# A change to a kernel

A Trainium2 kernel in raw Bass. Each change is traced through the code before it is run; then its result is given, and at the end why.

## The inputs

From the reference program:

~~~python
D_MODEL = 1024
BATCH = 1
SEQ = 256
DEPTH = 2
DA_HEADS = 4
DA_HEAD_DIM = 64
DA_QK_WIDTH = DA_HEADS * 2 * DA_HEAD_DIM
DA_WIDTH = DA_HEADS * 2 * DA_HEAD_DIM
MLA_HEADS = 8
MLA_Q_RANK = 256
MLA_KV_RANK = 128
MLA_NOPE = 64
MLA_ROPE = 32
MLA_V = 64
MLA_QK = MLA_NOPE + MLA_ROPE
MLA_WIDTH = MLA_HEADS * MLA_V
SSM_D_INNER = D_MODEL
SSM_HEAD_DIM = 64
SSM_HEADS = SSM_D_INNER // SSM_HEAD_DIM
SSM_GROUPS = 4
SSM_STATE = 128
SSM_CONV = 4
SSM_CHUNK = 128
SSM_CONV_DIM = SSM_D_INNER + 2 * SSM_GROUPS * SSM_STATE
FFN_DIM = 2816
FFN_CONV = 3
REL_BUCKETS = 32
REL_MAX_DIST = 128
ROPE_THETA = 10000.0
Q_BLOCK = 128
EPS = 1e-6
_IN_SIZES = (DA_QK_WIDTH, DA_QK_WIDTH, DA_WIDTH, MLA_Q_RANK, MLA_KV_RANK, MLA_ROPE,
             SSM_D_INNER, SSM_CONV_DIM, SSM_HEADS, 3 * D_MODEL)
IN_COLS = sum(_IN_SIZES)
_IN_OFFSETS = tuple(int(v) for v in np.cumsum(_IN_SIZES)[:-1])
f32 = jnp.float32
DEPTH_2 = 1
HEAD_DIM = 64
MIX_WIDTH = D_MODEL
A_WIDTH = A_HEADS * HEAD_DIM
def setup_inputs(seed=0):
    out = dict(first_inputs(seed))
    for name, value in second_inputs(seed + 1).items():
        if name != "x":
            out[name + "_2"] = value
    return out
def setup_inputs(seed=0):
    import zlib
    import numpy as np
    out = dict(_drawn_inputs(seed))
    spreads = {}
    factors = {'norm_mix': 3.187,
     'da_q_norm': 8.0,
     'da_k_norm': 5.042,
     'da_subln': 3.604,
     'mla_q_a_norm': 6.997,
     'mla_kv_a_norm': 5.219,
     'mla_q_norm': 5.474,
     'mla_k_norm': 8.0,
     'ssm_conv_b': 3.344,
     'ssm_norm': 2.969,
     'q_norm_g_2': 7.758,
     'k_norm_g_2': 4.533,
     'out_norm_a_g_2': 25.531,
     'out_norm_b_g_2': 25.237,
     'router_group_b_2': 33.344,
     'router_expert_b_2': 51.016,
     'final_norm_g_2': 7.548,
     'norm2_g_2': 8.0}
    for name, (base, spread) in spreads.items():
        noise = np.random.default_rng([zlib.crc32(name.encode()), seed]).standard_normal(out[name].shape)
        drawn = base * np.exp(spread * noise) if base else spread * noise
        out[name] = __import__('jax').numpy.asarray(drawn.astype(out[name].dtype))
    for name, factor in factors.items():
        out[name] = (out[name] * factor).astype(out[name].dtype)
    return out
~~~

## The kernel

This version passes the check below. Parts that the changes do not touch are left out, as marked.

~~~python
from contextlib import ExitStack
import numpy as np
import concourse.bass as bass
from concourse import mybir
F32 = mybir.dt.float32
I32 = mybir.dt.int32
ALU = mybir.AluOpType
ACT = mybir.ActivationFunctionType
AX = mybir.AxisListType.X
P = 128
D = 1024
SEQ = 256
T = SEQ // P
KT = D // P
DEPTH = 2
# ... lines 16 to 18 left out
ML_H, ML_N, ML_R, ML_V = 8, 64, 32, 64
ML_QK = ML_N + ML_R
# ... lines 21 to 143 left out
PAIR_CHUNKS = 3 * AT_ONCE
# ... lines 145 to 148 left out
UNITS = 6 * DEPTH
# ... lines 150 to 186 left out
def program(nc, a, consts, put_rows, out):
    ctx = ExitStack()
    with ctx:
        def sb(name, shape, dt=F32):
            return ctx.enter_context(nc.sbuf_tensor(name, [P] + shape, dt))[:]
        def sem(name):
            return ctx.enter_context(nc.semaphore(name))
        def bc(ap, axis, n):
            ap = ap.unsqueeze(axis)
            shape = list(ap.shape)
            shape[axis] = n
            return ap.to_broadcast(shape)
        def shaped(ap, *shape):
            if len(shape) == 1:
                return ap
            names = "abcd"[:len(shape)]
            return ap.rearrange(f"p ({' '.join(names)}) -> p {' '.join(names)}", **dict(zip(names, shape)))
# ... lines 204 to 231 left out
        yT = sb("yT", [8, SEQ])
        ysT = sb("ysT", [8, SEQ])
        kv = shaped(ysT.rearrange("p a b -> p (a b)"), T, 1024)
# ... lines 235 to 237 left out
        S = view(0, 1024)
        PT = view(1024, 8, P)
# ... lines 240 to 253 left out
        sqk = shaped(yT[:, 0:4].rearrange("p k n -> p (k n)"), T, ML_H, ML_N)
# ... lines 255 to 278 left out
        steps = [yT[:, 4 * i:4 * i + 4, :].rearrange("p h n -> p (h n)") for i in range(2)] + [view(2048 + 1024 * i, 1024) for i in range(6)]
# ... lines 280 to 301 left out
        PT2 = [shaped(yT[:, 4 * i:4 * i + 4, :].rearrange("p h n -> p (h n)"), 8, P) for i in range(2)]
# ... lines 303 to 313 left out
        xg = shaped(yT.rearrange("p h n -> p (h n)"), 2, KT, P)
# ... lines 315 to 320 left out
        sqx3 = shaped(yT.rearrange("p k n -> p (k n)"), T, D)
# ... lines 322 to 336 left out
        psums = sb("psums", [8])
        rps = sb("rps", [8])
# ... lines 339 to 351 left out
        csb = sb("csb", [T, SM_H])
        ecs = sb("ecs", [T, SM_H])
        acc = [ctx.enter_context(nc.psum_tensor(f"acc{b}", [P, 1024], F32))[:] for b in range(2)]
        aux = ctx.enter_context(nc.psum_tensor("aux", [P, 1024], F32))[:]
        aux2 = ctx.enter_context(nc.psum_tensor("aux2", [P, 512], F32))[:]
        pmod = ctx.enter_context(nc.psum_tensor("pmod", [P, 512], F32))[:]
        three_banks = [aux[:, 0:512], aux[:, 512:1024], aux2]
        ident = kc[:, K_ID:K_ID + P]
        tri = kc[:, K_TRI:K_TRI + P]
        landed = [sem(f"landed{s}") for s in range(SLOTS)]
        acc_full = [sem(f"acc_full{b}") for b in range(2)]
        acc_free = [sem(f"acc_free{b}") for b in range(2)]
        dn_done, dn_pair = sem("dn_done"), sem("dn_pair")
        part_ready = sem("part_ready")
        ada_done = sem("ada_done")
        x_in, places_in, vectors_in, rows_in, kc_in = (sem(n) for n in ("x_in", "places_in", "vectors_in", "rows_in", "kc_in"))
        step_ready, bias_full, bias_out, bias_put, bias_in = (sem(n) for n in ("step_ready", "bias_full", "bias_out", "bias_put", "bias_in"))
        early_full, early_out = sem("early_full"), sem("early_out")
        fill = sem("fill")
        c_silu, c_ready, c_in, c_wide, rope_ang, rope_done = sem("c_silu"), sem("c_ready"), sem("c_in"), sem("c_wide"), sem("rope_ang"), sem("rope_done")
        x_sq, x_ss, x_rt, h_scaled, h_ready = (sem(n) for n in ("x_sq", "x_ss", "x_rt", "h_scaled", "h_ready"))
        x_new = sem("x_new")
        al_exp, lam_arg, lam_exp = (sem(n) for n in ("al_exp", "lam_arg", "lam_exp"))
        qk_ss, qk_rt, qk_n = (sem(n) for n in ("qk_ss", "qk_rt", "qk_n"))
        qkT, qkT_out = sem("qkT"), sem("qkT_out")
# ... lines 377 to 386 stand in the diff
        dasel_ready, csT_full, csm_ready, r_full, seg_ready, seg_exp, m_ready, y_full, y_out = (
            sem(n) for n in ("dasel_ready", "csT_full", "csm_ready", "r_full", "seg_ready", "seg_exp", "m_ready", "y_full", "y_out"))
        st_full, st_out, yo_full, yo_out = (sem(n) for n in ("st_full", "st_out", "yo_full", "yo_out"))
        y_gated, y_rt, y_n, ysT_t, ysT_out, ysT_late = (sem(n) for n in ("y_gated", "y_rt", "y_n", "ysT_t", "ysT_out", "ysT_late"))
        merged_b, merged = sem("merged_b"), sem("merged")
        u_tap, u_silu, act_ready = (sem(n) for n in ("u_tap", "u_silu", "act_ready"))
        late_in, a2_n, b2_n, t2, t2_out = (sem(n) for n in ("late_in", "a2_n", "b2_n", "t2", "t2_out"))
        a2_ss, a2_rt = sem("a2_ss"), sem("a2_rt")
        on_full, on_rt, on_n, oT_t, oT_out = (sem(n) for n in ("on_full", "on_rt", "on_n", "oT_t", "oT_out"))
        h2_t, h2_out, lg_full, lg_sub, lg_exp, top_sub, top_exp = (
            sem(n) for n in ("h2_t", "h2_out", "lg_full", "lg_sub", "lg_exp", "top_sub", "top_exp"))
        og_ready, pos_full, routed = sem("og_ready"), sem("pos_full"), sem("routed")
        pm_ready, gx_full, gx_out, pt_full, pt_out = (sem(n) for n in ("pm_ready", "gx_full", "gx_out", "pt_full", "pt_out"))
        spent, g_silu, he_ready, he_t, he_out = (sem(n) for n in ("spent", "g_silu", "he_ready", "he_t", "he_out"))
        expert_in = [sem(f"expert_in{s}") if n is None else landed[n] for s, n in enumerate(RING_OF)]
        part_full, part_out, fold_full = sem("part_full"), sem("part_out"), sem("fold_full")
        yg_out, sc_full, x_added = sem("yg_out"), sem("sc_full"), sem("x_added")
        tok_t, tok_out, x_last, fin_ready, stored = (sem(n) for n in ("tok_t", "tok_out", "x_last", "fin_ready", "stored"))
        shaped_kv = lambda ap: ap.rearrange("p t (h n) -> p t h n", h=ML_H)
        block = ctx.enter_context(nc.Block())
        def release_of(l, name):
            if name.startswith("dn"):
                return dn_done, 6 * l + 6 + int(name[2:]) + 1
            if name.startswith("ada"):
                return part_ready, 12 * l + ADA_AHEAD + ADA_ORDER.index(int(name[3:])) + 1
# ... lines 412 to 414 left out
        def layer_source(name, l):
            def rows_of(w, c0, c1, r0=0, r1=D):
                n = (r1 - r0) // P
                return w[l:l + 1, r0:r1, c0:c1].rearrange("l (k p) n -> p (l k) n", p=P), n * (c1 - c0), n
# ... lines 419 to 447 left out
        def _(sp):
# ... lines 449 to 492 left out
            for i, name in enumerate(MID_CHUNKS):
# ... lines 494 to 498 left out
                w, c0, c1 = {"m_qa": ("w_in_2", 0, 512), "m_kva": ("w_in_2", 512, 768), "m_qb": ("w_in_2", 768, 1280),
                             "m_kb": ("w_in_2", 1280, 1792), "m_vb": ("w_in_2", 1792, 2304),
                             "m_wo0": ("w_out_2", 0, 512), "m_wo1": ("w_out_2", 512, 1024)}[name]
                sp.dma_start(shaped(ring[:, s, 0:KT * (c1 - c0)], KT, c1 - c0),
                             a[w].rearrange("l (k p) n -> p (l k) n", p=P)[:, :, c0:c1]).then_inc(landed[s], 16)
# ... lines 504 to 534 left out
        def _(pe):
            def transposes(ins_outs, signal):
                for src, dst in ins_outs:
                    n = src.shape[0]
                    last = pe.transpose(dst, src, ident[0:n, 0:n])
                last.then_inc(signal, 1)
            pe.wait_ge(fill, 1)
            def norm_sum(before, squared=sqx):
                for k in range(KT):
                    if k % 2 == 0:
                        pe.wait_ge(x_sq, 2 * before + k // 2 + 1)
                    mm = pe.matmul(aux2[:, 0:SEQ], ones, squared[:, k, :], start=(k == 0), stop=(k == KT - 1))
# ... lines 547 to 575 left out
            for l in range(DEPTH):
# ... lines 577 to 583 left out
                def feature_piece(use, j, w, c0, x, fresh=None):
                    n = w.shape[1]
                    for k in range(n):
                        if fresh is not None:
                            pe.wait_ge(h_ready, fresh + k + 1)
                        mm = pe.matmul(acc[LU.buf[use]][:, SEQ * j:SEQ * j + SEQ], w[:, k, c0:c0 + P], x[:, k, :],
# ... lines 590 to 616 left out
                for n in range(4):
                    i, h0 = n // 2, 2 * (n % 2)
                    if n == 3:
                        pe.wait_ge(qkT_out, 4 * l + 1)
                    transposes([(qk[:, i, t, P * (h0 + h):P * (h0 + h) + P], three_banks[n % 3][:, SEQ * h + P * t:SEQ * h + P * t + P])
# ... lines 622 to 643 left out
                def ml_unit(n):
                    return [(0, 0, 8, 1), (1, 0, 4, 2), (1, 4, 4, 2)][n]
                def da_scores(n):
                    t, h0, nh, nk = da_unit(n)
                    for i in range(nh):
                        for m in range(2):
                            mm = pe.matmul(aux[:, 512 * m + P * nk * i:512 * m + P * nk * (i + 1)],
                                           qTa[64 * m:64 * m + 64, h0 + i, P * t:P * t + P],
                                           kTa[64 * m:64 * m + 64, h0 + i, 0:P * nk], start=True, stop=True)
                    mm.then_inc(s_full, 1)
                def ml_scores(n):
                    t, h0, nh, nk = ml_unit(n)
                    for i in range(nh):
                        mm = pe.matmul(aux[:, P * nk * i:P * nk * (i + 1)], qTm[0:ML_QK, h0 + i, P * t:P * t + P],
                                       kTm[0:ML_QK, h0 + i, 0:P * nk], start=True, stop=True)
                    mm.then_inc(s_full, 1)
                def prob_transposes(count):
                    transposes([(S[:, P * i:P * i + P], aux[:, P * i:P * i + P]) for i in range(count)], t_full)
                def values(n, unit, width, v):
                    t, h0, nh, nk = unit
                    pe.wait_ge(t_out, l * 6 + n + 1)
                    if n:
                        pe.wait_ge(o_out, l * 6 + n)
                    for i in range(nh):
                        for k in range(nk):
                            mm = pe.matmul(aux2[:, width * i:width * i + width], PT[:, i * nk + k, :], v(h0 + i, k),
                                           start=(k == 0), stop=(k == nk - 1))
                    mm.then_inc(o_full, 1)
# ... lines 672 to 678 stand in the diff
                gate_pieces("gb1", 0, 3)
                pe.wait_ge(oa_n, l + 1)
                transposes([(o[:, t, P * j:P * j + P], aux[:, SEQ * j + P * t:SEQ * j + P * t + P])
                            for j in range(4) for t in range(T)], yaT_t)
                gate_pieces("gb1", 3, 4)
                pe.wait_ge(yaT_out, l + 1)
                pe.wait_ge(m_n, l + 1)
                for i in range(8):
                    if i >= 3:
                        pe.wait_ge(mT_out, 8 * l + i - 2)
# ... lines 689 to 695 stand in the diff
                    for u in range(2):
                        if n < 2:
                            if u == 0:
                                open_acc(f"z{n}")
                            token_piece(f"z{n}", u, 512 * u, w, hT)
                        else:
                            open_acc(f"ba{u}")
# ... lines 703 to 719 stand in the diff
                gate_pieces("xbc3", 0, 4)
                pe.wait_ge(xs_out, 2 * l + 1)
                xs_transposes(1)
                pe.wait_ge(xb_ready, 4 * l + 3)
# ... lines 724 to 729 stand in the diff
                    for g in range(SM_G):
                        mm = pe.matmul(aux2[:, P * g:P * g + P], xb[:, 8 + g, P * t:P * t + P],
                                       xb[:, 12 + g, P * t:P * t + P], start=True, stop=True)
                    mm.then_inc(cb_full, 1)
                def decays(hc):
                    pe.wait_ge(csm_ready, 4 * l + hc + 1)
                    for g in range(2):
                        pe.matmul(aux[:, 512 * g:512 * g + 512], ones[64 * g:64 * g + 64, :],
                                  csm[64 * g:64 * g + 64].rearrange("p h n -> p (h n)"), start=True, stop=True).then_inc(r_full, 1)
                def diagonal(hc):
                    t, h0 = hc // 2, 8 * (hc % 2)
                    pe.wait_ge(m_ready, 4 * l + hc + 1)
                    if hc == 0 or hc == 2:
                        pe.wait_ge(cb_out, 2 * l + t + 1)
                    else:
                        pe.wait_ge(y_out, 4 * l + hc)
                    for h in range(8):
                        mm = pe.matmul(aux2[:, SM_D * h:SM_D * h + SM_D], E[:, h, :],
                                       xdt[:, t, SM_D * (h0 + h):SM_D * (h0 + h + 1)], start=True, stop=True)
                    mm.then_inc(y_full, 1)
                pe.wait_ge(dasel_ready, l + 1)
                for hc in range(4):
                    mm = pe.matmul(pmod[:, P * hc:P * hc + P], dasel[:, hc, :], tri, start=True, stop=True)
                mm.then_inc(csT_full, 1)
# ... lines 754 to 759 left out
                for j in range(4):
                    feature_piece("bb1", j, w, 512 + P * j, yT[:, 4:8, :])
# ... lines 762 to 789 left out
                transposes([(y[:, 1, P * k:P * k + P], aux2[:, P * k:P * k + P]) for k in range(4)], ysT_t)
# ... lines 791 to 893 left out
            for u in range(8):
                pe.wait_ge(p_exp, UNITS + u + 1)
                if u:
                    pe.wait_ge(t_out, UNITS + 2 * u)
                for m in range(2):
                    transposes([(S2[u % 2][:, P * i:P * i + P], aux[:, P * i:P * i + P]) for i in range(4 * m, 4 * m + 4)], t_full)
# ... lines 900 to 905 left out
                if u:
                    pe.wait_ge(o_out, UNITS + u)
                for m in range(2):
                    pe.wait_ge(t_out, UNITS + 2 * u + m + 1)
                    for i in range(2):
                        head = 4 * (u % 2) + 2 * i + m
                        for k in range(T):
                            v = va2[:, k, D2 * (head // 4):D2 * (head // 4 + 1)] if u < 4 else vb2[:, k, D2 * head:D2 * head + D2]
                            mm = pe.matmul(aux2[:, D2 * (2 * i + m):D2 * (2 * i + m + 1)], PT2[u % 2][:, 2 * (2 * m + i) + k, :], v,
                                           start=(k == 0), stop=(k == T - 1))
                mm.then_inc(o_full, 1)
# ... lines 917 to 963 left out
            def hidden(c0, b, dst):
                for e in range(AT_ONCE):
                    static_in(c0 + e)
                for k in range(KT):
                    for e in range(AT_ONCE):
                        w = shaped(slots8[(c0 + e) % W_SLOTS], KT, DE)
# ... lines 970 to 992 left out
            def turn():
                transposes([(he[:, P * j:P * j + P], aux2[:, P * j:P * j + P]) for j in range(4)], he_t)
            def down(c0):
                for e in range(AT_ONCE):
                    static_in(c0 + e)
                for k in range(4):
                    for n in range(2):
                        for e in range(AT_ONCE):
                            w = shaped(slots8[(c0 + e) % W_SLOTS], 4, D)
# ... lines 1002 to 1017 left out
            for q in range(PAIRS):
                b, c0 = q % 2, PAIR_CHUNKS * q
                pe.wait_ge(gx_out, q + 1)
                hidden(c0, b, acc[b][:, 0:512])
# ... lines 1022 to 1026 left out
                hidden(c0 + AT_ONCE, b, acc[b][:, 512:1024])
# ... lines 1028 to 1040 left out
                down(c0 + 2 * AT_ONCE)
# ... lines 1042 to 1071 left out
        def _(act_):
            act = act_
            copy = lambda dst, src: act.activation(dst, src, ACT.Copy)
# ... lines 1075 to 1089 left out
            root(rstd, aux2[:, 0:SEQ], D, (x_rt, 1))
            for g in range(STEP_GROUPS):
                act.wait_ge(bias_full, 2 * g + 2)
                copy(bias1[:, g, :] if g < 4 else bias0[:, g - 4, :], acc[1][:, 512 * (g % 2):512 * (g % 2) + 512]).then_inc(bias_out, 1)
            act.drain().then_inc(acc_free[1], 1)
            for l in range(DEPTH):
# ... lines 1096 to 1112 left out
                def exps(n, blocks):
                    act.wait_ge(s_max, l * 6 + n + 1)
                    for i, s in enumerate(blocks):
                        last = act.activation(s, s, ACT.Exp, bias=nmx[:, i:i + 1], accum_out=psums[:, i:i + 1])
                    last.then_inc(p_exp, 1)
                def take_transposes(n, count):
                    act.wait_ge(t_full, l * 6 + n + 1)
                    copy(PT[:, 0:count, :], shaped(aux[:, 0:P * count], count, P)).then_inc(t_out, 1)
                def norm_root():
                    squares(4 * l + 2)
                    act.wait_ge(x_ss, 2 * l + 2)
                    root(rstd, aux2[:, 0:SEQ], D, (x_rt, 1))
# ... lines 1125 to 1146 left out
                for i, name in enumerate(("q", "k")):
                    for t in range(T):
                        src = full(name, t)[:, 512 * t:512 * t + 512]
                        copy(qk[:, i, t, :], src)
# ... lines 1151 to 1156 left out
                for t in range(T):
                    last = copy(va[:, t, :], full("v", t)[:, 512 * t:512 * t + 512])
# ... lines 1159 to 1161 left out
                for t in range(T):
                    src = full("ml", t)[:, 512 * t:512 * t + ML_W + SM_H]
                    copy(ml[:, t, :], src)
                    for i, (c0, c1) in enumerate(((0, Q_RANK), (Q_RANK, Q_RANK + KV_RANK), (Q_RANK + KV_RANK, ML_W))):
                        last = act.activation(junk[:, ML_W * t + c0:ML_W * t + c1], src[:, c0:c1], ACT.Square, accum_out=ssl[:, t, i:i + 1])
# ... lines 1167 to 1170 left out
                for n in range(4):
                    act.wait_ge(qkT, 4 * l + n + 1)
                    dst = (qTa, kTa)[n // 2][:, 2 * (n % 2):2 * (n % 2) + 2, :].rearrange("p h n -> p (h n)")
                    i = act.activation(dst, three_banks[n % 3], ACT.Copy, scale=wqk) if n < 2 else copy(dst, three_banks[n % 3])
                    i.then_inc(qkT_out, 1)
                act.wait_ge(cT_t, l + 1)
                for j, c in enumerate((V_QA, V_QA + 1, V_KVA)):
                    last = act.activation(cT[:, j, :], aux[:, SEQ * j:SEQ * j + SEQ], ACT.Copy, scale=cc[:, c:c + 1])
                last.then_inc(cT_out, 1)
                act.wait_ge(dt_abs, l + 1)
                act.activation(dt, dt, ACT.Exp)
                act.drain()
                act.activation(dt, dt, ACT.Ln, bias=epsc[:, 1:2]).then_inc(dt_ln, 1)
                for t in range(T):
                    copy(qb[:, t].rearrange("p h n -> p (h n)"), full(f"uq{t}", 0)[:, 0:768]).then_inc(*free(f"uq{t}"))
                for t in range(T):
                    copy(kv[:, t, :], full(f"ukv{t}", 0)).then_inc(*free(f"ukv{t}"))
                act.drain()
                act.activation(sqq, qb, ACT.Square)
                act.activation(sqk, shaped_kv(kv)[:, :, :, 0:ML_N], ACT.Square).then_inc(m_sq, 1)
                act.wait_ge(cs_out, l + 1)
                act.activation(ecs, csb, ACT.Exp).then_inc(ecs_out, 1)
                for n, filler in enumerate(("ga0", "ga1", "gb0")):
                    t, h0, nh, nk = [(0, 0, 4, 1), (1, 0, 2, 2), (1, 2, 2, 2)][n]
                    K = P * nk
                    exps(n, [S[:, 512 * m + K * i:512 * m + K * (i + 1)] for m in range(2) for i in range(nh)])
                    if n == 0:
                        act.wait_ge(m_ss, l + 1)
                        root(rs[:, 0:32], ss[:, 0:32], ML_QK, (m_rt, 1))
# ... lines 1200 to 1206 stand in the diff
                act.drain()
                root(sso, sso, 2 * DA_D, (oa_rt, 1))
                gate("gb1", 0, 2)
                act.wait_ge(yaT_t, l + 1)
                act.activation(yT[:, 0:4, :].rearrange("p h n -> p (h n)"), aux, ACT.Copy, scale=subw).then_inc(yaT_out, 1)
                gate("gb1", 2, 4)
                for i in range(8):
                    act.wait_ge(mT_t, 8 * l + i + 1)
                    dst, t, h0 = (qTm, kTm)[i // 4], i // 2 % 2, 4 * (i % 2)
                    copy(dst[0:ML_QK, h0:h0 + 4, P * t:P * t + P], shaped(three_banks[i % 3], 4, P)[0:ML_QK]).then_inc(mT_out, 1)
                for n in range(3):
                    t, h0, nh, nk = [(0, 0, 8, 1), (1, 0, 4, 2), (1, 4, 4, 2)][n]
                    exps(3 + n, [S[:, P * nk * i:P * nk * (i + 1)] for i in range(nh)])
                    for u in range(T):
                        if n < 2:
                            src = full(f"z{n}", u)[:, 512 * u:512 * u + 512]
                            act.activation(zb[:, u, 512 * n:512 * n + 512], src, ACT.Tanh, scale=0.5).then_inc(z_tanh, 1)
                        if u == 0:
                            take_transposes(3 + n, 8)
                def conv_silu(c):
                    for j in range(4):
                        f = 4 * c + j
                        act.activation(xb[:, f, :], full(f"xbc{c}", j | 1)[:, SEQ * j:SEQ * j + SEQ], ACT.Identity,
                                       scale=swh[:, 48 + f:49 + f], bias=swh[:, 64 + f:65 + f]).then_inc(tap0, 1)
                    freed(f"xbc{c}")
                    act.activation(th, xb[:, 4 * c:4 * c + 4, :].rearrange("p h n -> p (h n)"), ACT.Tanh).then_inc(c_tanh, 1)
                def take_xs(t):
# ... lines 1234 to 1241 stand in the diff
                conv_silu(3)
                take_xs(1)
                act.wait_ge(bm_t, l + 1)
                copy(bmt, aux2).then_inc(bm_out, 1)
                def seg_exps(hc):
                    act.wait_ge(seg_ready, 4 * l + hc + 1)
                    act.activation(E, E, ACT.Exp).then_inc(seg_exp, 1)
                def squares_y(part):
                    t = part and 1
                    act.wait_ge(y_gated, 3 * l + part + 1)
                    for g in ((0, 1, 2, 3), (0, 1), (2, 3))[part]:
                        act.activation((th, sqy)[t][:, 256 * g:256 * g + 256], y[:, t, 256 * g:256 * g + 256], ACT.Square,
                                       accum_out=ss[:, SM_G * t + g:SM_G * t + g + 1])
                    act.drain()
                def root_y(part):
                    c0, c1 = ((0, 4), (4, 6), (6, 8))[part]
                    root(rs[:, c0:c1], ss[:, c0:c1], D // SM_G, (y_rt, 1))
                def take_ysT(turn):
                    act.wait_ge(ysT_t, 3 * l + turn)
                    t = turn > 1
                    for k in range(4):
                        last = act.activation(ysT[:, k, P * t:P * t + P], (aux, aux2)[t][:, P * k:P * k + P], ACT.Copy, scale=cc[:, V_SN + k:V_SN + k + 1])
                    last.then_inc(ysT_out, 1)
                seg_exps(0)
# ... lines 1266 to 1269 left out
                copy(stT, aux).then_inc(st_out, 1)
# ... lines 1271 to 1295 left out
                root(rstd, aux2[:, 0:SEQ], D, (x_rt, 1))
            def square_x(n):
                squares(4 * DEPTH + 2 * (n - 1), (sqx, sqx2)[n - 1])
            def root_x(n):
                act.wait_ge(x_ss, 2 * DEPTH + n)
                root(rstd, aux2[:, 0:SEQ], D, (x_rt, 1))
# ... lines 1302 to 1304 left out
            for t in range(T):
                src = mid_full("m_qa", t)[:, 512 * t:512 * t + 512]
                copy(qa2[:, t, :], src)
                last = act.activation(sqa2[:, t, :], src, ACT.Square)
            last.then_inc(acc_free[MU.buf["m_qa"]], 1)
            for t in range(T):
                src = mid_full("m_kva", t)[:, 512 * t:512 * t + 256]
                copy(ka2[:, t, :], src[:, 0:P])
                act.activation(sqk2[:, t, :], src[:, 0:P], ACT.Square)
                last = copy(va2[:, t, :], src[:, P:2 * P])
# ... lines 1315 to 1322 left out
            act.activation(rps[:, 0:1], epsc[:, 0:1], ACT.Exp)
            act.wait_ge(t2, 1)
            copy(qTa2.rearrange("p h n -> p (h n)"), aux).then_inc(t2_out, 1)
            copy(vb2[:, 0, :], mid_full("m_vb", 0)[:, 0:512])
            act.wait_ge(t2, 2)
            copy(kTa2.rearrange("p h n -> p (h n)"), aux[:, 0:512]).then_inc(t2_out, 1)
            copy(vb2[:, 1, :], mid_full("m_vb", 1)[:, 512:1024]).then_inc(acc_free[MU.buf["m_vb"]], 1)
# ... lines 1330 to 1334 left out
            for u in range(8):
                act.wait_ge(s_max, UNITS + u + 1)
                for i in range(4):
                    s = S2[u % 2][:, SEQ * i:SEQ * i + SEQ]
                    last = act.activation(s, acc[1 - u % 2][:, SEQ * i:SEQ * i + SEQ] if u < 4 else s, ACT.Exp,
                                          bias=nmx[:, 4 * (u % 2) + i:4 * (u % 2) + i + 1], accum_out=psums[:, 4 * (u % 2) + i:4 * (u % 2) + i + 1])
                last.then_inc(p_exp, 1)
                for m in range(2):
                    act.wait_ge(t_full, UNITS + 2 * u + m + 1)
                    copy(PT2[u % 2][:, 4 * m:4 * m + 4, :], shaped(aux[:, 512 * m:512 * m + 512], 4, P)).then_inc(t_out, 1)
# ... lines 1345 to 1353 left out
            for t in range(T):
                copy(x_tok[:, t, :], acc[1 - t]).then_inc(tok_out, 1)
            for t in range(T):
                act.wait_ge(h2_t, t + 1)
                copy(shaped(h2t[:, t, :], KT, P), aux.rearrange("p (m k) -> p k m", k=KT)).then_inc(h2_out, 1)
# ... lines 1359 to 1362 left out
            def take_gathered(b, bank, n):
                act.wait_ge(gx_full, n)
                copy(xg[:, b], shaped(acc[bank], KT, P)).then_inc(gx_out, 1)
                act.wait_ge(pt_full, n)
                copy(pmT[:, b], pmod[:, 256:256 + SEQ]).then_inc(pt_out, 1)
# ... lines 1368 to 1370 left out
            def turn_back(n):
                act.wait_ge(he_t, n)
                copy(heT, shaped(aux2, 4, P)).then_inc(he_out, 1)
            def take_down(whole):
                act.wait_ge(spent, whole)
                copy(ygs, aux).then_inc(yg_out, 1)
# ... lines 1377 to 1385 left out
            with act.Fori(0, trips) as i:
                take_gathered(0, 1, i + (PAIRS + 1))
                for m, part in enumerate((hs, he)):
                    act.wait_ge(part_full, i * (3 * PARTS) + PARTS * (m + 1))
                    copy(part, acc[0][:, 512 * m:512 * m + 512]).then_inc(part_out, 1)
# ... lines 1391 to 1394 left out
                copy(ygs, aux).then_inc(yg_out, 1)
# ... lines 1396 to 1412 left out
        def _(dve):
# ... lines 1414 to 1472 left out
            dve.reciprocal(rstd, rstd)
# ... lines 1474 to 1487 left out
            for l in range(DEPTH):
# ... lines 1489 to 1498 left out
                def invert_root(n):
                    dve.wait_ge(x_rt, 2 * l + n + 1)
                    dve.reciprocal(rstd, rstd)
# ... lines 1502 to 1551 left out
                dve.reciprocal(rs[:, 0:32], rs[:, 0:32])
# ... lines 1553 to 1560 left out
                dve.reciprocal(rsl[:, :, 0:2], rsl[:, :, 0:2])
# ... lines 1562 to 1572 left out
                tt(krr, ml[:, :, Q_RANK + KV_RANK:ML_W], bc(rc[:, R_MK + ML_N:R_MK + ML_QK], 1, T), ALU.mult)
# ... lines 1574 to 1591 left out
                def latent_norms():
                    dve.wait_ge(m_rt, l + 1)
                    dve.reciprocal(rs[:, 0:32], rs[:, 0:32])
                    D_()
                    tt(qheads, qheads, bc(rs[:, 0:16], 2, ML_QK), ALU.mult)
                    for t in range(T):
                        tt(kb[:, t, :, 0:ML_N], shaped_kv(kv)[:, t, :, 0:ML_N], bc(rs[:, 16 + 8 * t:24 + 8 * t], 2, ML_N), ALU.mult)
                        tt(kb[:, t, :, ML_N:], bc(krr[:, t, :], 1, ML_H), bc(rs[:, 16 + 8 * t:24 + 8 * t], 2, ML_R), ALU.mult)
                    D_()
                def latent_gains():
                    tt(qheads, qheads, bc(rc[:, R_MQ:R_MQ + ML_QK], 1, T * ML_H), ALU.mult)
                    tt(kheads[:, :, 0:ML_N], kheads[:, :, 0:ML_N], bc(rc[:, R_MK:R_MK + ML_N], 1, T * ML_H), ALU.mult)
                    D_()
                def latent_rope():
                    rope(qb[:, :, :, ML_N:ML_N + 16], qb[:, :, :, ML_N + 16:], bc(rcos, 2, ML_H), bc(rsin, 2, ML_H), tmp1, tmp2, rot1)
                    D_().then_inc(m_n, 1)
                for n in range(3):
                    t, h0, nh, nk = [(0, 0, 4, 1), (1, 0, 2, 2), (1, 2, 2, 2)][n]
                    K = P * nk
                    k0 = P if t else 0
                    dve.wait_ge(s_full, l * 6 + n + 1)
                    maps = [shaped(S[:, 512 * m:512 * m + K * nh], nh, K) for m in range(2)]
                    for m in range(2):
                        tt(maps[m], shaped(aux[:, 512 * m:512 * m + K * nh], nh, K), biasm[:, h0:h0 + nh, k0:k0 + K], ALU.add)
                    D_()
                    for m in range(2):
                        last = dve.tensor_reduce(nmx[:, nh * m:nh * m + nh], maps[m], AX, ALU.max, negate=True)
                    last.then_inc(s_max, 1)
                    if n == 0:
                        latent_sums()
                    dve.wait_ge(p_exp, l * 6 + n + 1)
                    dve.reciprocal(rps[:, 0:2 * nh], psums[:, 0:2 * nh])
                    D_()
                    ts(nlr[:, 0:nh], rps[:, nh:2 * nh], lamv[:, 7:8], None, ALU.mult)
                    D_()
                    for i in range(nh):
                        ts(maps[1][:, i, :], maps[1][:, i, :], nlr[:, i:i + 1], None, ALU.mult)
                    D_()
                    for i in range(nh):
                        last = stt(maps[0][:, i, :], maps[0][:, i, :], rps[:, i:i + 1], maps[1][:, i, :], ALU.mult, ALU.add)
                    last.then_inc(w_mix, 1)
                    (latent_norms, latent_gains, latent_rope)[n]()
                dve.wait_ge(oa_rt, l + 1)
                dve.reciprocal(sso, sso)
                D_()
                heads = o.rearrange("p t (h d) -> p (t h) d", d=2 * DA_D)
                tt(heads, heads, bc(sso.rearrange("p t h -> p (t h)"), 2, 2 * DA_D), ALU.mult).then_inc(oa_n, 1)
                for n in range(3):
                    t, h0, nh, nk = [(0, 0, 8, 1), (1, 0, 4, 2), (1, 4, 4, 2)][n]
                    K = P * nk
                    dve.wait_ge(s_full, l * 6 + 3 + n + 1)
                    mask = kc[:, K_CM + (P if t else 0):K_CM + (P if t else 0) + K]
# ... lines 1644 to 1649 stand in the diff
                            part = zb[:, u, 512 * n:512 * n + 512]
                            last = stt(part, part, 1.0, acc[LU.buf[f"z{n}"]][:, 512 * u:512 * u + 512], ALU.add, ALU.mult)
                        last.then_inc(*free(f"z{n}"))
                    else:
# ... lines 1654 to 1665 stand in the diff
                        d = 3 - k
                        for j in range(4):
                            f = 4 * c + j
                            last = stt(xb[:, f, d:], acc[LU.buf[f"xbc{c}"]][:, SEQ * j:SEQ * j + SEQ - d], swh[:, 16 * k + f:16 * k + f + 1],
                                       xb[:, f, d:], ALU.mult, ALU.add)
                        if k:
                            D_()
                    last.then_inc(*free(f"xbc{c}"))
                    dve.wait_ge(c_tanh, 4 * l + c + 1)
                    part = xb[:, 4 * c:4 * c + 4, :].rearrange("p h n -> p (h n)")
                    stt(part, th, 1.0, part, ALU.add, ALU.mult).then_inc(xb_ready, 1)
                    if c < 3:
                        ada(7 + c)
                def select_heads():
                    dve.memset(dasel, 0.0)
                    D_()
                    for hc in range(4):
                        t, h0 = hc // 2, 8 * (hc % 2)
                        last = dve.tensor_copy(dasel[:, hc, :].rearrange("p (g j) -> p g j", g=2)[:, :, 0:4], shaped(da[:, t, h0:h0 + 8], 2, 4))
                    last.then_inc(dasel_ready, 1)
                def spread_sums(hc):
                    if hc == 0:
                        dve.wait_ge(csT_full, l + 1)
                    tt(csm, bc(pmod[:, P * hc:P * hc + P], 1, 4), bc(kc[:, K_ROW:K_ROW + 4], 2, P), ALU.mult).then_inc(csm_ready, 1)
                def take_cb(t):
                    dve.wait_ge(cb_full, 2 * l + t + 1)
                    tt(cbm, shaped(aux2, SM_G, P), bc(tri, 1, SM_G), ALU.mult).then_inc(cb_out, 1)
# ... lines 1693 to 1695 left out
                def gate_y(part):
                    t, c0, c1 = ((0, 0, D), (1, 0, 512), (1, 512, D))[part]
                    stt(y[:, t, c0:c1], y[:, t, c0:c1], 0.5, zb[:, t, c0:c1], ALU.mult, ALU.mult).then_inc(y_gated, 1)
                def norm_y(part):
# ... lines 1700 to 1702 left out
                    dve.reciprocal(r_, r_)
# ... lines 1704 to 1721 left out
                for hc in range(4):
                    t, h0 = hc // 2, 8 * (hc % 2)
                    dve.wait_ge(r_full, 8 * l + 2 * hc + 2)
                    tt(E, shaped(aux, 8, P), bc(csb[:, t, h0:h0 + 8], 2, P), ALU.subtract)
# ... lines 1726 to 1729 left out
                    half_y, half_x = y[:, t, SM_D * h0:SM_D * (h0 + 8)], xs[:, t, SM_D * h0:SM_D * (h0 + 8)]
                    tt(shaped(half_y, 8, SM_D), shaped(half_x, 8, SM_D), bc(rc[:, R_SD + h0:R_SD + h0 + 8], 2, SM_D), ALU.mult)
                    D_()
                    dve.wait_ge(seg_exp, 4 * l + hc + 1)
                    if t == 0:
                        tt(xe[:, h0:h0 + 8, :], shaped(xdt[:, t, SM_D * h0:SM_D * (h0 + 8)], 8, SM_D),
# ... lines 1736 to 1738 left out
                    tt(groups, groups, bc(cbm[:, h0 // 4:h0 // 4 + 2, :], 2, 4), ALU.mult).then_inc(m_ready, 1)
# ... lines 1740 to 1751 left out
                    tt(half_y, half_y, aux2, ALU.add).then_inc(y_out, 1)
# ... lines 1753 to 1813 left out
            def norm_x(n, gain):
                dve.wait_ge(x_rt, 2 * DEPTH + n)
                dve.reciprocal(rstd, rstd)
# ... lines 1817 to 1825 left out
            dve.tensor_reduce(ss[:, 16:20], sqk2.rearrange("p t (h d) -> p (t h) d", d=D2), AX, ALU.add).then_inc(a2_ss, 1)
            dve.wait_ge(a2_rt, 1)
            dve.reciprocal(rs[:, 0:20], rs[:, 0:20])
            D_()
            qh, kh = qa2.rearrange("p t (h d) -> p (t h) d", d=D2), ka2.rearrange("p t (h d) -> p (t h) d", d=D2)
            tt(qh, qh, bc(rs[:, 0:16], 2, D2), ALU.mult)
            tt(kh, kh, bc(rs[:, 16:20], 2, D2), ALU.mult)
            D_()
            tt(qh, qh, bc(qn2, 1, 16), ALU.mult)
            tt(kh, kh, bc(kn2, 1, 4), ALU.mult)
            D_()
            def rope2(x, heads, cos, sin):
                v = x.rearrange("p t (h s d) -> p t h s d", s=2, d=32)
                c, s = (bc(shaped(kc[:, at:at + 64], T, 32), 2, heads) for at in (cos, sin))
                rope(v[:, :, :, 0, :], v[:, :, :, 1, :], c, s, rt1[:, :, 0:heads], rt2[:, :, 0:heads], rr1[:, :, 0:heads])
            rope2(qa2, H2, K_AC, K_AS)
            rope2(ka2, 2, K_AC, K_AS)
            for i in range(2):
                for t in range(T):
                    dve.tensor_copy(kd2[:, t, :, i, :], shaped(ka2[:, t, :], 2, D2))
            D_().then_inc(a2_n, 1)
            for name in ("m_qb", "m_kb"):
                dve.wait_ge(acc_free[MU.buf[name]], MU.turn[name] + 1)
            rope2(qb2, H2, K_LC, K_LS)
            rope2(kb2, H2, K_LC, K_LS)
# ... lines 1851 to 1857 stand in the diff
            def norm_output(n):
                dve.wait_ge(on_rt, n + 1)
                dve.reciprocal(ssq[:, n, :], ssq[:, n, :])
                D_()
                for t in range(T):
                    last = ts(o2[n][:, t, :], o2[n][:, t, :], ssq[:, n, t:t + 1], None, ALU.mult)
                last.then_inc(on_n, 1)
            def output_T(n):
                dve.wait_ge(oT_t, n + 1)
                gain = cols2[:, (W_OA, W_OB)[n]:(W_OA, W_OB)[n] + 4]
                tt(hT[:, 4 * n:4 * n + 4, :], shaped((aux, acc[0])[n], 4, SEQ), bc(gain, 2, SEQ), ALU.mult).then_inc(oT_out, 1)
            def take_linear(n):
                dve.wait_ge(t2, 3 + n)
                j0, dst = 2 * (n % 2), (qTb2, kTb2)[n // 2]
                dve.tensor_copy(dst[:, j0:j0 + 2, :], shaped(pmod, 2, SEQ)).then_inc(t2_out, 1)
            def largest(u):
                b, t = u % 2, u // 2 % 2
                dve.wait_ge(s_full, UNITS + u + 1)
                src = shaped(acc[1 - b], 4, SEQ)
                if u >= 4:
                    dst = shaped(S2[b], 4, SEQ)
                    tt(dst, src, bc(kc[:, K_LNC + SEQ * t:K_LNC + SEQ * (t + 1)], 1, 4), ALU.add)
                    D_()
                    src = dst
                dve.tensor_reduce(nmx[:, 4 * b:4 * b + 4], src, AX, ALU.max, negate=True).then_inc(s_max, 1)
            largest(0)
            for u in range(8):
# ... lines 1885 to 1893 left out
                dve.wait_ge(p_exp, UNITS + u + 1)
                dve.reciprocal(rps[:, 4 * b:4 * b + 4], psums[:, 4 * b:4 * b + 4])
# ... lines 1896 to 1941 left out
            dve.reciprocal(gp, gp)
# ... lines 1943 to 1945 left out
            dve.reciprocal(w1, w1)
# ... lines 1947 to 2036 left out
            for t in range(T):
                dve.wait_ge(x_rt, 2 * DEPTH + 2 + t + 1)
                dve.reciprocal(ssq[:, 0, t:t + 1], ssq[:, 0, t:t + 1])
# ... lines 2040 to 2067 left out
~~~

## The check

Each version is built for the chip and then run in the instruction-level simulator with its race detector on. The run must end, and the outputs must be finite and agree with the reference within bounds. A version can fail by a data race, a semaphore race, a deadlock, NaN or inf, wrong values, a read of memory that it has not written, or a refusal by the build. The simulator fills memory that was never written with NaN and refuses most reads of bytes that still belong to an earlier tile.

## Change 1, to the kernel above

~~~diff
--- before.py
+++ after.py
@@ -377,10 +377,9 @@
         ml_rt, c_n, cT_t, cT_out = (sem(n) for n in ("ml_rt", "c_n", "cT_t", "cT_out"))
         dt_abs, dt_ln, dt_ready = (sem(n) for n in ("dt_abs", "dt_ln", "dt_ready"))
         s_full, s_max, p_exp, w_mix = (sem(n) for n in ("s_full", "s_max", "p_exp", "w_mix"))
-        t_full, t_out, o_full, o_out = (sem(n) for n in ("t_full", "t_out", "o_full", "o_out"))
+        t_full, t_out, o_full, o_out, mo_full = (sem(n) for n in ("t_full", "t_out", "o_full", "o_out", "mo_full"))
         oa_rt, oa_n, yaT_t, yaT_out = (sem(n) for n in ("oa_rt", "oa_n", "yaT_t", "yaT_out"))
         m_sq, m_ss, m_rt, m_n, mT_t, mT_out = (sem(n) for n in ("m_sq", "m_ss", "m_rt", "m_n", "mT_t", "mT_out"))
-        ybT_t, ybT_out = sem("ybT_t"), sem("ybT_out")
         z_tanh, tap0, c_tanh, xb_ready = (sem(n) for n in ("z_tanh", "tap0", "c_tanh", "xb_ready"))
         xsT_t, xs_out, cs_full, cs_out, ecs_out = (sem(n) for n in ("xsT_t", "xs_out", "cs_full", "cs_out", "ecs_out"))
         bm_t, bm_out, cb_full, cb_out = (sem(n) for n in ("bm_t", "bm_out", "cb_full", "cb_out"))
@@ -672,7 +671,7 @@
                 for n, filler in enumerate(("ga0", "ga1", "gb0")):
                     da_scores(n)
                     gate_pieces(filler, 0, 3)
-                    pe.wait_ge(w_mix, l * 3 + n + 1)
+                    pe.wait_ge(w_mix, l * 6 + n + 1)
                     prob_transposes(4)
                     gate_pieces(filler, 3, 4)
                     values(n, da_unit(n), 2 * DA_D, lambda h, k: va[:, k, 2 * DA_D * h:2 * DA_D * (h + 1)])
@@ -689,7 +688,18 @@
                     src, t, h0 = (qb, kb)[i // 4], i // 2 % 2, 4 * (i % 2)
                     transposes([(src[:, t, h0 + h, :], three_banks[i % 3][0:ML_QK, P * h:P * h + P]) for h in range(4)], mT_t)
                 pe.wait_ge(mT_out, 8 * l + 8)
-                v_of = lambda h, k: kv[:, k, P * h + ML_N:P * h + P]
+                def ml_values(n):
+                    t, h0, nh, nk = ml_unit(n)
+                    pe.wait_ge(t_out, l * 6 + 3 + n + 1)
+                    pe.wait_ge(o_out, l * 6 + 3 + n)
+                    for i in range(0, nh, 2):
+                        for k in range(nk):
+                            for e in range(2):
+                                h = h0 + i + e
+                                mm = pe.matmul(aux2[ML_V * e:ML_V * e + ML_V, P * (i // 2):P * (i // 2) + P], kv[:, k, P * h + ML_N:P * h + P],
+                                               PT[:, (i + e) * nk + k, :], start=(k == 0), stop=(k == nk - 1))
+                                if k == nk - 1 and i == nh - 2:
+                                    mm.then_inc(mo_full, 1)
                 for n in range(3):
                     ml_scores(n)
                     w = shaped(arrived(f"z{n}"), KT, 512) if n < 2 else shaped(arrived("ba"), 4, D)
@@ -703,17 +713,13 @@
                             for j in range(4):
                                 feature_piece(f"ba{u}", j, w, 512 * u + P * j, yT[:, 0:4, :])
                         if u == 0:
-                            pe.wait_ge(p_exp, l * 6 + 3 + n + 1)
+                            pe.wait_ge(w_mix, l * 6 + 3 + n + 1)
                             prob_transposes(8)
-                    values(3 + n, ml_unit(n), ML_V, v_of)
+                    ml_values(n)
                 gate_pieces("xbc0", 0, 4)
-                pe.wait_ge(o_out, l * 6 + 6)
-                transposes([(o[:, t, P * j:P * j + P], aux[:, SEQ * j + P * t:SEQ * j + P * t + P])
-                            for j in range(4) for t in range(T)], ybT_t)
                 gate_pieces("xbc1", 0, 4)
                 gate_pieces("xbc2", 0, 4)
                 pe.wait_ge(xb_ready, 4 * l + 2)
-                pe.wait_ge(ybT_out, l + 1)
                 def xs_transposes(t):
                     transposes([(xb[:, k, P * t:P * t + P], aux[:, P * k:P * k + P]) for k in range(KT)], xsT_t)
                 xs_transposes(0)
@@ -724,6 +730,7 @@
                 transposes([(xb[:, 8 + g, 0:P], aux2[:, P * g:P * g + P]) for g in range(SM_G)], bm_t)
                 w = shaped(arrived("bb"), 4, D)
                 open_acc("bb0")
+                pe.wait_ge(o_out, l * 6 + 6)
                 for j in range(4):
                     feature_piece("bb0", j, w, P * j, yT[:, 4:8, :])
                 def cb(t):
@@ -1200,7 +1207,7 @@
                     gate(filler, 0, 2)
                     take_transposes(n, 4)
                     gate(filler, 2, 4)
-                    act.wait_ge(o_full, l * 6 + n + 1)
+                    act.wait_ge(o_full, l * 3 + n + 1)
                     for i in range(nh):
                         act.activation(junk[:, 512 * (n % 2) + P * i:512 * (n % 2) + P * (i + 1)], aux2[:, P * i:P * i + P], ACT.Square, accum_out=sso[:, t, h0 + i:h0 + i + 1])
                     copy(o[:, t, P * h0:P * (h0 + nh)], aux2[:, 0:P * nh]).then_inc(o_out, 1)
@@ -1234,8 +1241,6 @@
                     act.wait_ge(xsT_t, 2 * l + t + 1)
                     copy(xs[:, t, :], aux).then_inc(xs_out, 1)
                 conv_silu(0)
-                act.wait_ge(ybT_t, l + 1)
-                copy(yT[:, 4:8, :].rearrange("p h n -> p (h n)"), aux).then_inc(ybT_out, 1)
                 conv_silu(1)
                 conv_silu(2)
                 take_xs(0)
@@ -1644,6 +1649,10 @@
                     tt(shaped(S, nh, K), shaped(aux, nh, K), bc(mask, 1, nh), ALU.add)
                     D_()
                     dve.tensor_reduce(nmx[:, 0:nh], shaped(S, nh, K), AX, ALU.max, negate=True).then_inc(s_max, 1)
+                    dve.wait_ge(p_exp, l * 6 + 3 + n + 1)
+                    dve.reciprocal(rps[:, 0:nh], psums[:, 0:nh])
+                    D_()
+                    tt(shaped(S, nh, K), shaped(S, nh, K), bc(rps[:, 0:nh], 2, K), ALU.mult).then_inc(w_mix, 1)
                     if n < 2:
                         for u in range(T):
                             dve.wait_ge(z_tanh, 4 * l + 2 * n + u + 1)
@@ -1654,12 +1663,9 @@
                         for u in range(2):
                             part = gates[:, 0, 4 * u:4 * u + 4, :].rearrange("p k n -> p (k n)")
                             stt(part, part, 1.0, full(f"ba{u}", 3), ALU.add, ALU.mult).then_inc(*free(f"ba{u}"))
-                    dve.wait_ge(p_exp, l * 6 + 3 + n + 1)
-                    dve.reciprocal(rps[:, 0:nh], psums[:, 0:nh])
-                    D_()
-                    dve.wait_ge(o_full, l * 6 + 3 + n + 1)
-                    tt(shaped(o[:, t, ML_V * h0:ML_V * (h0 + nh)], nh, ML_V), shaped(aux2[:, 0:ML_V * nh], nh, ML_V),
-                       bc(rps[:, 0:nh], 2, ML_V), ALU.mult).then_inc(o_out, 1)
+                    dve.wait_ge(mo_full, 6 * l + 2 * n + 2)
+                    c0 = 4 + h0 // 2
+                    dve.tensor_copy(yT[:, c0:c0 + nh // 2, P * t:P * t + P], shaped(aux2[:, 0:P * nh // 2], nh // 2, P)).then_inc(o_out, 1)
                 for c in range(4):
                     dve.wait_ge(tap0, 16 * l + 4 * c + 4)
                     for k in (2, 1, 0):
@@ -1851,7 +1857,7 @@
             D_().then_inc(b2_n, 1)
             def take_output(u):
                 t, n = u // 2 % 2, u // 4
-                dve.wait_ge(o_full, UNITS + u + 1)
+                dve.wait_ge(o_full, UNITS // 2 + u + 1)
                 dst = o2[n][:, t, 256 * (u % 2):256 * (u % 2) + 256].rearrange("p (i m d) -> p i m d", i=2, m=2)
                 r = rps[:, 4 * (u % 2):4 * (u % 2) + 4].rearrange("p (m i) -> p i m", m=2)
                 tt(dst, shaped(aux2[:, 0:256], 2, 2, D2), bc(r, 3, D2), ALU.mult).then_inc(o_out, 1)
~~~

### Trace

1. Hunks in order.
   - Semaphores: `mo_full` is added, `ybT_t` and `ybT_out` are dropped.
   - PE differential loop: the `w_mix` wait goes from `l * 3` to `l * 6`.
   - PE latent part: `ml_values` replaces `values` with `v_of`. It writes `aux2` as two 64-partition halves and reads `kv` and `PT`.
   - PE latent loop: the wait before `prob_transposes(8)` moves from `p_exp` to `w_mix`. The ybT transposes through `aux` and two waits go.
   - PE `bb0`: gains `o_out, l * 6 + 6`.
   - ACT: the `o_full` wait becomes `l * 3 + n + 1`. The copy into `yT[:, 4:8]` goes.
   - DVE latent loop: `S` is scaled by `rps` and increments `w_mix`. The old scaling into `o` becomes a `tensor_copy` from `aux2` to `yT`.
   - DVE `take_output`: `UNITS // 2`.

2. Layout. `pe.matmul(aux2[64e:64e+64, P*(i//2):...], kv[:, k, P*h+64:P*h+128], PT[:, (i+e)*nk+k, :])` has lhsT of 128 keys by 64 dims and rhs of 128 keys by 128 queries. The result is 64 dims by 128 queries.
   - The old path put head h at `o` columns 64h, and its transpose j gave partition 64*(h%2)+d in block j = h//2.
   - The new path, with `h0` even, gives e = h%2 and block i//2, copied to `c0 = 4 + h0 // 2` plus the block. These are the same places.
   - n=0: `yT[:, 4:8, 0:128]` from `aux2[:, 0:512]`. n=1: `yT[:, 4:6, 128:256]` from 256 columns. n=2: `yT[:, 6:8, 128:256]`. Every one of the eight half-blocks is written once per layer, and shapes agree.

3. Does the PT index match? `prob_transposes(8)` turns S block `i*nk + k` into the same block of `PT`. For n=1, head 3 with k=1 is block 7, and `(2+1)*2+1` = 7. It matches.

4. Do interleaved groups damage each other in one bank? For nk=2 the order is k0e0 (start), k0e1 (start), k1e0, k1e1. The Trainium skill's PSUM page says a first matmul clears bits over the bank times the 32-partition quadrants it writes. e=0 covers quadrants 0 and 1, e=1 covers 2 and 3, so k0e1 leaves e=0's bits alone. The next pair's start clears bits of finished columns, not data. The sums hold.

5. Legality: M=64 at start partition 0 or 64 is a column tile the engine offers. Both tiles use all 128 rows, so no two row tiles share the bank. VectorE reads one PSUM input and writes SBUF. All dtypes are F32.

6. `mo_full` counts. The increment fires at k = nk-1 and i = nh-2, for e=0 and e=1: two per unit. n=0 waits 2, n=1 waits 4, n=2 waits 6; layer 1 waits 8, 10, 12. Both halves' last matmuls are counted, and earlier ones complete before them in program order. One engine raises it, and each wait needs every increment up to then.

7. `w_mix` counts. DVE raises it three times in the differential loop and three in the latent loop. Layer 0 waits 1..3 and 4..6, layer 1 waits 7..9 and 10..12. They agree.

8. `o_full` counts. Only `values` in the differential loop raises it now, 3 per layer, so ACT waits 1..3 and then 4..6. After two layers it stands at 6 = `UNITS // 2`, and `take_output(0)` waits 7. The second block's PE loop raises one per u. The printed waits all fit; lines 885 to 893 of the DVE tail's numbering and their neighbours are not printed. `o_out` still gets three from ACT and three from DVE per layer, so `UNITS + u` stands.

   Correction: the unprinted DVE range is 1885 to 1893.

9. Normalisation. DVE waits `p_exp, l*6+3+n+1`, takes the reciprocal of `psums[:, 0:nh]`, runs `D_()`, and multiplies `shaped(S, nh, K)` by `bc(rps[:, 0:nh], 2, K)`. Each row of S is a query on its partition, so the scale reaches the right query before the transpose. Is `rps` or `psums` overwritten early? ACT's next exps wait for the next `s_max`, later in the DVE queue, and the next reciprocal follows a `D_()`. Scaling weights instead of sums changes only rounding.

10. Hazards on S, PT and aux. PE transposes S after `w_mix`, which follows DVE's add and reads of `aux`. The next DVE write to S waits for `s_full`, from a matmul behind those transposes. ACT's next write to PT waits for a `t_full` issued behind `ml_values` of the unit before. Each reuse is closed by its wait.

11. Does anything cycle? PE at n: scores, z piece u=0, wait `w_mix`. That needs `p_exp`, which needs only `s_max`; neither depends on the z or ba pieces. ACT then does the tanh for u=0, whose piece PE has finished, and takes the transposes. PE goes on to u=1 and `ml_values`, waiting `t_out` and `o_out, l*6+3+n`. For n=0 that is ACT's third differential increment, for n=2 DVE's copy of n=1. At n=2 DVE raises `w_mix` before it waits for `full(f"ba{u}", 3)`, so ba1 can follow. Accumulators are freed before the `mo_full` wait, as xbc0 needs. No cycle appears.

12. What did the removed waits cover?
    - `aux`: `xs_transposes(0)` now follows the last `prob_transposes(8)` directly. ACT's read of it is complete, since `ml_values(2)` waited `t_out, l*6+6` on the same queue.
    - `aux2`: the `bm_t` transposes are issued before the new `o_out` wait. PE has by then passed `xb_ready, 4*l+3`, raised by DVE behind the copy out of `aux2` with `D_()` calls between. The bank is released.
    - ACT's `conv_silu(1)` once came after `ybT_t`. It still waits `full("xbc1", ...)`, from PE work behind all `ml_values`, so any buffer sharing bytes with `PT`, `S` or `kv` is past its PE reads.
    - `o` is now read only by DVE's scaling in place before `oa_n` and by the yaT transposes, and keeps finite differential data.

13. Is `yT[:, 4:8]` in use when DVE writes it earlier than ACT did? The printed alias live in the layer, `sqk`, takes `yT[:, 0:4]`, and so does the ba input. Last layer's bb readers on PE lie behind the `s_full` and `mo_full` that DVE has awaited. Readers bb0 and bb1 come after `pe.wait_ge(o_out, l * 6 + 6)`, which counts the third DVE copy.

14. Weighing. No printed count, address or order fails. The riskiest new access is PE's bb0 read of `yT[:, 4:8, :]` together with the early rewrite of `aux2`. The first is closed by `pe.wait_ge(o_out, l * 6 + 6)`, the second by `pe.wait_ge(xb_ready, 4 * l + 3)`. What remains is unprinted aliases and an unprinted `o_full` wait. The forecast is a pass.

Verdict before the run: it passes the check (chance of passing: 88 in 100).

### Result

The version passed the check. It also gave the right result on a Trainium2 chip.

## Why change 1 passed

A near version deadlocked:

~~~text
DeadlockException: Deadlock detected!
simulate(): machine quiescent with 53 timeline(s) still parked — deadlock:
  core 0 I-204: parked on SemWait { wait: SyncWait { sync_type: semaphore, id: 105, ant_name: Some("acc_full1"), wait_mode: sem_ge_imm, wait_value: Some(74), wait_reg: None }, receive_overhead_ns: 0 }
  core 0 I-2463: parked on SemWait { wait: SyncWait { sync_type: semaphore, id: 155, ant_name: Some("w_mix"), wait_mode: sem_ge_imm, wait_value: Some(8), wait_reg: None }, receive_overhead_ns: 29 }
[cut]
~~~

From that version to this one:

~~~diff
--- before.py
+++ after.py
@@ -1208,5 +1208,5 @@
                     take_transposes(n, 4)
                     gate(filler, 2, 4)
-                    act.wait_ge(o_full, l * 6 + n + 1)
+                    act.wait_ge(o_full, l * 3 + n + 1)
                     for i in range(nh):
                         act.activation(junk[:, 512 * (n % 2) + P * i:512 * (n % 2) + P * (i + 1)], aux2[:, P * i:P * i + P], ACT.Square, accum_out=sso[:, t, h0 + i:h0 + i + 1])
@@ -1858,5 +1858,5 @@
             def take_output(u):
                 t, n = u // 2 % 2, u // 4
-                dve.wait_ge(o_full, UNITS + u + 1)
+                dve.wait_ge(o_full, UNITS // 2 + u + 1)
                 dst = o2[n][:, t, 256 * (u % 2):256 * (u % 2) + 256].rearrange("p (i m d) -> p i m d", i=2, m=2)
                 r = rps[:, 4 * (u % 2):4 * (u % 2) + 4].rearrange("p (m i) -> p i m", m=2)
~~~

The easy place to break is a shared counter whose increments the change halves. `values` was called six times per layer; now only the three differential calls raise `o_full`, because `ml_values` raises `mo_full` instead. Semaphore values persist across layers, so every `o_full` wait needs the new stride. In layer 1 the first increment brings the count to 4, and `act.wait_ge(o_full, l * 3 + n + 1)` asks for exactly 4. After both layers the count is 6, and `UNITS // 2 + u + 1` asks first for 7, with `UNITS` equal to 12.

The near version kept `l * 6 + n + 1`. In layer 1 ACT would ask for 7 while the count is 4. ACT then never reaches the next `exps`, `p_exp` stays short, and DVE cannot raise `w_mix` again. PE stops at `pe.wait_ge(w_mix, l * 6 + n + 1)` with l = 1 and n = 1, which is 8: the `w_mix` value in the message, I-2463. The message as cut does not show the ACT wait itself; that it is the origin follows from the count. The `acc_full1` wait for 74 is likely a consequence. The second differing hunk would ask for 13 where the count reaches 7, but it lies beyond the first stop and was not run.

The rule is counting from the code: a wait value must be reachable by the increments that remain.

The trace in hindsight. The forecast was right. Step 8 decided it: three increments per layer, ACT waits 1 to 3 then 4 to 6, and `take_output(0)` waits 7 on a base of 6. Step 7 gives the `w_mix` value 8 that the near version's message shows. Steps 8 and 14 left open an unprinted `o_full` wait, and step 14 unprinted aliases of the buffers; the simulator pass settles both for the simulator, and the right result on the chip agrees with it. Step 4's quadrant argument rests on the skill's PSUM page, and the chip result is consistent with it.

To carry over. When a change moves some producers from a shared running semaphore to a new one, recount the old semaphore's increments per layer and check every remaining wait on it, including later-stage waits that start from the accumulated total.
